# A change to a kernel

A Trainium2 kernel in raw Bass. Each change is traced through the code before it is run; then its result is given, and at the end why.

## The inputs

From the reference program:

~~~python
D_MODEL = 1024
BATCH = 1
SEQ = 256
DEPTH = 2
CHUNK = 64
HEAD_DIM = 64
ATTN_WIDTH = D_MODEL // 2
RWKV_WIDTH = D_MODEL - ATTN_WIDTH
N_Q_HEADS = ATTN_WIDTH // HEAD_DIM
N_KV_HEADS = 2
GQA_GROUP = N_Q_HEADS // N_KV_HEADS
KV_WIDTH = N_KV_HEADS * HEAD_DIM
WINDOW = 128
WINDOW_CHUNKS = WINDOW // CHUNK
N_RWKV_HEADS = RWKV_WIDTH // HEAD_DIM
DECAY_LORA = max(32, int(round(1.8 * D_MODEL ** 0.5 / 32)) * 32)
AAA_LORA = max(32, int(round(1.8 * D_MODEL ** 0.5 / 32)) * 32)
GATE_LORA = max(32, int(round(0.6 * D_MODEL ** 0.8 / 32)) * 32)
RWKV_LNX_EPS = 64e-5
PEER_HEADS = 8
PEER_TOPK = 16
N_SUBKEYS = 128
N_EXPERTS = N_SUBKEYS * N_SUBKEYS
PEER_HALF = 128
PEER_TOKEN_BLOCK = 128
PLE_DIM = 256
NORM_EPS = 1e-6
NEG_INF = -1e30
OFF_Q = 0
OFF_K = OFF_Q + ATTN_WIDTH
OFF_V = OFF_K + KV_WIDTH
OFF_RWKV = OFF_V + KV_WIDTH
RWKV_IN = 3 * RWKV_WIDTH + DECAY_LORA + AAA_LORA + GATE_LORA
IN_WIDTH = OFF_RWKV + RWKV_IN
kernel_name = "hybrid_swa_rwkv7_peer_block"
~~~

The reference program's inputs, by name, type and shape:

~~~text
x: float32 [1, 256, 1024]
p: float32 [2, 1, 256, 256]
norm_mix: float32 [2, 1024]
w_in: float32 [2, 1024, 2592]
b_in: float32 [2, 2592]
attn_sinks: float32 [2, 8]
attn_out_norm: float32 [2, 512]
rwkv_mu: float32 [2, 1824]
rwkv_w0: float32 [2, 512]
rwkv_w_up: float32 [2, 64, 512]
rwkv_a0: float32 [2, 512]
rwkv_a_up: float32 [2, 64, 512]
rwkv_g_up: float32 [2, 160, 512]
rwkv_k_k: float32 [2, 512]
rwkv_k_a: float32 [2, 512]
rwkv_r_k: float32 [2, 8, 64]
rwkv_lnx_w: float32 [2, 512]
rwkv_lnx_b: float32 [2, 512]
w_out: float32 [2, 1024, 1024]
norm_ffn: float32 [2, 1024]
peer_wq: float32 [2, 1024, 2048]
peer_keys: float32 [2, 2, 128, 128]
peer_u: float32 [2, 16384, 1024]
peer_v: float32 [2, 16384, 1024]
norm_ple: float32 [2, 1024]
ple_proj: float32 [2, 256, 1024]
ple_gate: float32 [2, 1024, 1024]
norm_final: float32 [1024]
~~~

## The kernel

This version passes the check below. Parts that the changes do not touch are left out, as marked.

~~~python
from contextlib import ExitStack
import numpy as np
import concourse.bass as bass
from concourse import mybir
F32 = mybir.dt.float32
F32R = mybir.dt.float32r
F16 = mybir.dt.float16
U32 = mybir.dt.uint32
ALU = mybir.AluOpType
ACT = mybir.ActivationFunctionType
AX = mybir.AxisListType
P = 128
# ... lines 13 to 15 left out
CHUNK, HD, NH, NKV = 64, 64, 8, 2
NCHUNK = SEQ // CHUNK
# ... lines 18 to 20 left out
RW_TILES, IN_TILES = 15, 21
# ... lines 22 to 50 left out
K_ID, K_ONES, K_PMASK, K_LMASK, K_EYE, K_RESET, K_DIST0, K_DIST1, K_IOTA, K_IOTA16 = 0, 128, 256, 384, 768, 832, 1088, 1216, 1472, 1600
NCONST = 1616
LEVELS = 6
# ... lines 54 to 59 left out
def half(c):
    return slice(64 * c, 64 * c + 64)
# ... lines 62 to 79 left out
def projection_tile(layer, stage, k):
    slab, first = {"in": (S_IN, 0), "out": (S_OUT, IN_TILES), "wq": (S_WQ, IN_TILES + KT), "ple": (S_PLE, N_PRE)}[stage]
    peer = stage == "ple"
    by_pool = stage == "wq" and k >= WQ_DVE
    low = layer * POOL_ALL + k - WQ_DVE if by_pool else layer * DVE_ALL + first + k + (DVE_U + DVE_V - POOL_WQ) * peer
    return Tile(layer, slab + k // 2, k % 2, layer * N_ALL + first + k + 2 * NSUB * peer, low, by_pool)
def hybrid_encoder(nc, x, w_slabs, peer_slabs, vecs, consts, p_t, g_final, out):
    with ExitStack() as ctx:
        def sem(name):
            return ctx.enter_context(nc.semaphore(name))
# ... lines 90 to 96 left out
        cst = place("cst", 14336, [NCONST])
# ... lines 98 to 113 left out
        fm = place("fm", R + 5904, [RW_TILES, SEQ])
        prods = place("prods", R + 1808, [TB * NH, 4, CHUNK])
        sw = place("sw", M - 16, [4, SEQ])
        csum = place("csum", M + 1008, [4, SEQ])
        wedge = place("wedge", M + 2032, [4, NCHUNK, CHUNK + 1])
# ... lines 119 to 124 left out
        Mone = place("Mone", R + 24064, [TB * NH, CHUNK])
        PX = (place("PX0", M + 4096, [TB * NH, CHUNK]), place("PX1", M + 7168, [TB * NH, CHUNK]))
        X = place("X", R + 9216, [TB * NH, CHUNK])
        XS = place("XS", R + 10240, [TB * NH, CHUNK])
        XT = place("XT", R + 21504, [TB * NH, CHUNK])
# ... lines 130 to 146 left out
        bonus_v = place("bonus_v", R + 18432, [4, SEQ])
# ... lines 148 to 178 left out
        PS = ctx.enter_context(nc.psum_tensor("PS", [P, 8, 512], F32))
        ident = cst[:, K_ID:K_ID + P]
        ones2 = cst[:, K_ONES:K_ONES + P]
        iota = cst[:, K_IOTA:K_IOTA + NSUB]
        iota16 = cst[:, K_IOTA16:K_IOTA16 + TOPK]
        nil = zeros[:].bitcast(F16)[:, 0:P]
        nil512 = nil.unsqueeze(1).broadcast_to([P, 4, P])
# ... lines 186 to 195 left out
        in_x0, in_x1, in_c, in_c2, in_v, in_p, in_g, p_hi, p_lo = (sem(n) for n in ("in_x0", "in_x1", "in_c", "in_c2", "in_v", "in_p", "in_g", "p_hi", "p_lo"))
        filled = [sem(f"filled{i}") for i in range(RING)]
        part_hi, low_dve, low_pool, part_used = (sem(n) for n in ("part_hi", "low_dve", "low_pool", "part_used"))
        zeros_made = sem("zeros_made")
        sumsq, rms, xn_ready, xT_ps, hT_hi, hT_lo = (sem(n) for n in ("sumsq", "rms", "xn_ready", "xT_ps", "hT_hi", "hT_lo"))
        x_ready, out_ps, gate_ps = (sem(n) for n in ("x_ready", "out_ps", "gate_ps"))
        bq_ready, in_evac, mixed = (sem(n) for n in ("bq_ready", "in_evac", "mixed"))
        vtA_ps, vtA_ready, sc_ps, lg_made, nm_ready, p_ready = (sem(n) for n in ("vtA_ps", "vtA_ready", "sc_ps", "lg_made", "nm_ready", "p_ready"))
        pT_ps, pT_ready, pv_ps, ao_ready, ao_ssq, ao_ms, ao_rms, ao_normed, aoT_ps, yTa_hi, yTa_ready = (
            sem(n) for n in ("pT_ps", "pT_ready", "pv_ps", "ao_ready", "ao_ssq", "ao_ms", "ao_rms", "ao_normed", "aoT_ps", "yTa_hi", "yTa_ready"))
        lora_in, lora_ps, gates_ready, g_ready = (sem(n) for n in ("lora_in", "lora_ps", "gates_ready", "g_ready"))
        kk_ready = sem("kk_ready")
        sqk_ready, kss_ps, kss_max, knorm, rn_ps, csum_ready, decay_ready = (
# ... lines 209 to 216 stand in the diff
            sem(n) for n in ("yc_ready", "ysq_ready", "yv_ready", "ystd", "yn_ready", "yT_ps", "yg_ready", "yTr_hi", "yTr_ready"))
        q_ready, psc_ps, psc_ready = (sem(n) for n in ("q_ready", "psc_ps", "psc_ready"))
        bd_ready, bexp_ready, slot_ready, slot_ps, slot_T = (sem(n) for n in ("bd_ready", "bexp_ready", "slot_ready", "slot_ps", "slot_T"))
        parts_made, repeated = sem("parts_made"), sem("repeated")
        is_i2_made, hots_made, spread_ps, gates_summed, gated = (sem(n) for n in ("is_i2_made", "hots_made", "spread_ps", "gates_summed", "gated"))
        ga_ready, w_hi, w_lo, peer_ps = (sem(n) for n in ("ga_ready", "w_hi", "w_lo", "peer_ps"))
        sgm_ready, ple_sum = (sem(n) for n in ("sgm_ready", "ple_sum"))
        out_ready, out_done = sem("out_ready"), sem("out_done")
        dve_step, act_step, pool_step = sem("dve_step"), sem("act_step"), sem("pool_step")
# ... lines 226 to 233 left out
        def _(sp):
            for tb in range(TB):
                sp.dma_start(xres[:, tb], x[:, tb]).then_inc((in_x0, in_x1)[tb], 16)
            sp.dma_start(cst[:, 0:K_PMASK], consts[:, 0:K_PMASK]).then_inc(in_c, 16)
# ... lines 238 to 256 left out
            for L in range(DEPTH):
                for n in range(S_PEER + RING):
# ... lines 259 to 262 left out
                    if L == 0 and n == 1:
                        sp.dma_start(cst[:, K_PMASK:], consts[:, K_PMASK:]).then_inc(in_c2, 16)
# ... lines 265 to 292 left out
        def _(pool):
# ... lines 294 to 303 left out
                    pool.wait_ge(sumsq, TB * r + tb + 1)
                    link(pool.tensor_scalar(rstd[:, tb:tb + 1], ssq[:, tb:tb + 1], EPS, None, ALU.add))
                    pool.tensor_tensor(rstd[:, tb:tb + 1], rstd[:, tb:tb + 1], minus_half, ALU.pow).then_inc(rms, 1)
            for L in range(DEPTH):
                norm(3 * L)
                pool.wait_ge(ao_ms, L + 1)
                pool.tensor_tensor(arstd, assq, minus_half.broadcast_to([P, TB]), ALU.pow).then_inc(ao_rms, 1)
                pool.wait_ge(kss_max, L + 1)
# ... lines 312 to 317 stand in the diff
                    pool.wait_ge(part_hi, tile.count + 1)
                    b = tile.count % DEEP
                    pool.tensor_tensor(low[:, b], raw(tile.slab, tile.half), high[:, b].bitcast(F32), ALU.subtract).then_inc(low_pool, 1)
                def split_tile(half, place, count, j):
                    pool.wait_ge(part_hi, count + 1)
                    b = (c0[L] + j) % DEEP
                    pool.tensor_tensor(low[:, b], ring[:, place, half * D:(half + 1) * D], high[:, b].bitcast(F32), ALU.subtract).then_inc(low_pool, 1)
                with pool.Fori(0, POOL_U // 8) as i:
# ... lines 326 to 330 left out
        def _(act):
# ... lines 332 to 336 left out
            def split(tile):
                if tile.count >= DEEP:
                    act.wait_ge(part_used, tile.count - DEEP + 1)
                act.wait_ge(filled[tile.slab % RING], 16 * fills(tile.layer, tile.slab))
                act.copy(high[:, tile.count % DEEP], raw(tile.slab, tile.half)).then_inc(part_hi, 1)
# ... lines 342 to 355 left out
            for L in range(DEPTH):
                V = vec[:, L]
                def early():
                    if L:
                        for k in range(1, 3):
                            split(projection_tile(L, "in", k))
                    else:
                        split(projection_tile(L, "in", 0))
                        act.wait_ge(in_v, 16)
                norm(3 * L, V[:, C_GMIX:C_GMIX + KT], early)
                for k in range(3 if L else 1, 4):
                    split(projection_tile(L, "in", k))
                if L == 0:
                    act.wait_ge(in_p, 16)
                    act.copy(pTh[:], praw[:]).then_inc(p_hi, 1)
# ... lines 371 to 377 left out
                def evacuate_pT(n):
                    act.wait_ge(pT_ps, 6 * L + n + 1)
                    src = PS[:, PT_BANKS[n]]
                    if n < 2:
                        act.copy(PT0[:, 4 * n:4 * n + 4], src.rearrange("p (a b) -> p a b", a=4)).then_inc(pT_ready, 1)
                    else:
                        act.copy(PT1[:, 2 * (n - 2):2 * (n - 1)], src.rearrange("p (a c b) -> p a c b", a=2, c=2)).then_inc(pT_ready, 1)
                for m in range(IN_TILES):
# ... lines 386 to 395 left out
                    if m + 4 < IN_TILES:
                        split(projection_tile(L, "in", m + 4))
                    if m == 8:
                        act.wait_ge(vtA_ps, L + 1)
                        act.copy(vtA[:], PS[:, 0, 0:TB * P]).then_inc(vtA_ready, 1)
# ... lines 401 to 414 left out
                act.activation(xw_t[0:64], fm[0:64, T_LORA], ACT.Tanh).then_inc(lora_in, 1)
# ... lines 416 to 423 left out
                act.activation(xg_s[:, :, :], fm[:, T_GATE:T_GATE + 2], ACT.Sigmoid).then_inc(lora_in, 1)
# ... lines 425 to 432 left out
                act.copy(gT[:], PS[:, 2:4].rearrange("p a (b c) -> p (a b) c", b=2)).then_inc(g_ready, 1)
                ends = wedge[:, :, :, CHUNK].rearrange("p t c -> p c t")
                act.wait_ge(decay_ready, 2 * L + 1)
                act.copy(wend[0:64], ends[0:64])
                act.copy(wend[64:128, :, 0:2], ends[64:128, :, 2:4])
                act.copy(wend[64:128, :, 2:4], ends[64:128, :, 0:2]).then_inc(wend_ready, 1)
                def token_order(n):
                    act.wait_ge(tok_ps, 2 * (3 * L + n + 1))
                    act.copy((vtok, btok, ktok)[n][:], PS[:, TOK_BANKS[n]:TOK_BANKS[n] + 2]).then_inc(tok_ready, 1)
                token_order(0)
                act.wait_ge(bonus_ps, L + 1)
                act.copy(bonus_v[:], PS[:, 2:4].rearrange("p a (b c) -> p (a b) c", b=2)).then_inc(bonus_ready, 1)
                token_order(1)
                token_order(2)
                for n in range(4, 8):
                    act.wait_ge(prod_ps, 8 * L + n + 1)
                    s = 8 * (n // 2 % 2) + n % 2
# ... lines 450 to 465 stand in the diff
                    act.wait_ge(yc_ready, NCHUNK * L + c + 1)
                    act.activation(quarter(ysq, c), quarter(yc, c), ACT.Square, scale=HD ** -0.5).then_inc(ysq_ready, 1)
                def root(c):
                    act.wait_ge(yv_ready, NCHUNK * L + c + 1)
                    act.activation(gvar[:, 4 * c:4 * c + 4], gvar[:, 4 * c:4 * c + 4], ACT.Sqrt).then_inc(ystd, 1)
                for c in range(NCHUNK):
                    act.wait_ge(sa_ps, 2 * (NCHUNK * L + c + 1))
                    act.copy(sa[:].rearrange("p (a b) d -> p a (b d)", a=2), PS[:, B_SA:B_SA + 2, 0:128]).then_inc(sa_ready, 1)
# ... lines 474 to 478 left out
                    act.copy(quarter(ytok, c).rearrange("p (a b) -> p a b", a=2), PS[:, B_Y:B_Y + 2, 0:128]).then_inc(y_ready, 1)
# ... lines 480 to 482 left out
                for n in range(2):
                    split(projection_tile(L, "out", 4 + n))
                    act.wait_ge(yg_ready, 2 * L + n + 1)
                    act.copy(hTh[:, 4 + 2 * n:6 + 2 * n], ytmp[:, 2 * n:2 * n + 2]).then_inc(yTr_hi, 1)
                for k in range(6, KT):
                    split(projection_tile(L, "out", k))
                for k in range(2):
                    split(projection_tile(L, "wq", k))
                def rest():
                    for k in range(2, 4):
                        split(projection_tile(L, "wq", k))
                norm(3 * L + 1, V[:, C_GFFN:C_GFFN + KT], rest)
                act.activation(stat[:, 152:153], minus_half, ACT.Gelu)
                def split_tile(count, j, place, half, fill):
                    act.wait_ge(part_used, c0[L] + count - DEEP + 1)
                    act.wait_ge(filled[place], fill)
                    act.copy(high[:, (c0[L] + j) % DEEP], ring[:, place, half * D:(half + 1) * D]).then_inc(part_hi, 1)
                def split_u(i, j):
                    split_tile(8 * i + j, j, j // 2 % RING, j % 2, 16 * fills(L, S_PEER + j // 2) + 16 * i)
                def scores_out(m):
                    act.wait_ge(psc_ps, HC * L + m + 1)
                    act.copy(sc[:, :, m], PS[:, m % 4, 0:SEQ].rearrange("p (a b) -> p a b", a=TB)).then_inc(psc_ready, 1)
                for m in range(HC):
                    tile = projection_tile(L, "wq", m)
                    act.wait_ge(part_used, tile.count + 1)
                    act.copy(qT[:, m], PS[:, 4 + m % 4, 0:SEQ]).then_inc(q_ready, 1)
                    if m + 4 < HC:
                        split(projection_tile(L, "wq", m + 4))
# ... lines 511 to 521 left out
                def split_w(s, place, j, v_before):
                    act.wait_ge(part_used, c0[L] + 1 + v_before)
                    act.copy(WH[:, j % 2:j % 2 + 1], GA[:, bass.ds(place, 1)]).then_inc(w_hi, 1)
                g0 = NGROUPS * NQ * L
                def repeat(g, group, b):
# ... lines 527 to 529 left out
                    act.copy(repeats[:, b], decoded[:, :, tokens].unsqueeze(3).broadcast_to([P, 4, GROUP, REP])).then_inc(repeated, 1)
# ... lines 531 to 534 left out
                for e in range(A_EXP, A_LOOP):
                    if e == A_TOP:
                        act.wait_ge(slot_ps, L + 1)
                        act.copy(decoded[:, 0:2], PS[:, 4].rearrange("p (a b) -> p a b", a=2))
# ... lines 539 to 597 left out
                for k in range(4):
                    split(projection_tile(L, "ple", k))
                split(projection_tile(L, "ple", 4))
# ... lines 601 to 604 left out
                for k in range(5, 10):
                    split(projection_tile(L, "ple", k))
                act.activation(ahead, minus_half, ACT.Sigmoid)
                for n in range(4):
                    if n == 2 and L < DEPTH - 1:
                        split(projection_tile(L + 1, "in", 0))
# ... lines 611 to 618 left out
        def _(dve):
# ... lines 620 to 624 left out
            def split(tile):
                dve.wait_ge(part_hi, tile.count + 1)
                b = tile.count % DEEP
                dve.tensor_tensor(low[:, b], raw(tile.slab, tile.half), high[:, b].bitcast(F32), ALU.subtract).then_inc(low_dve, 1)
            def norm(r, gain, meanwhile=None):
                for tb in range(TB):
                    dve.wait_ge(rms, TB * r + tb + 1)
                    dve.tensor_scalar(xn[:, tb], xres[:, tb], rstd[:, tb:tb + 1], None, ALU.mult).then_inc(xn_ready, 1)
# ... lines 633 to 635 left out
            def transposed_lows(r, gain):
                for k in range(KT):
                    dve.wait_ge(hT_hi, KT * r + k // 2 * 2 + 2)
                    dve.scalar_tensor_tensor(hTl[:, k], PS[:, k // 2, (k % 2) * SEQ:(k % 2 + 1) * SEQ], gain[:, k:k + 1],
                                             hTh[:, k].bitcast(F32), ALU.mult, ALU.subtract).then_inc(hT_lo, 1)
            def bc(col, n):
                return col.unsqueeze(2).broadcast_to([P, col.shape[1], n])
            for L in range(DEPTH):
                V = vec[:, L]
                def early():
                    if L:
                        split(projection_tile(L, "in", 1))
                    else:
                        split(projection_tile(L, "in", 0))
                        dve.wait_ge(in_v, 16)
                norm(3 * L, V[:, C_GMIX:C_GMIX + KT], early)
                for k in range(2 if L else 1, 4):
                    split(projection_tile(L, "in", k))
# ... lines 654 to 658 left out
                dve.tensor_scalar(bq8, V[:, C_BIN:C_BIN + T_K], HD ** -0.5, None, ALU.mult).then_inc(bq_ready, 1)
# ... lines 660 to 663 left out
                def logits(tb, h0, h1, banks):
                    nk = P * (tb + 1)
                    dist = cst[:, K_DIST1:K_DIST1 + nk] if tb else cst[:, K_DIST0:K_DIST0 + nk]
                    for h in range(h0, h1):
                        at, per = (h - h0) * nk, 512 // nk
                        src = PS[:, banks[(h - h0) // per], at % 512:at % 512 + nk]
                        ins = dve.scalar_tensor_tensor((lg1 if tb else lg0)[:, h], dist, -SLOPES[h], src, ALU.mult, ALU.add)
                    ins.then_inc(lg_made, 1)
                def maxima(tb):
                    c = slice(tb * NH, (tb + 1) * NH)
                    link(dve.tensor_reduce(amax[:, c], (lg1 if tb else lg0)[:], AX.X, ALU.max))
                    link(dve.tensor_tensor(amax[:, c], amax[:, c], sinks, ALU.max))
                    dve.tensor_scalar(anm[:, c], amax[:, c], -1.0, None, ALU.mult)
                    dve.tensor_tensor(asink[:, c], sinks, amax[:, c], ALU.subtract).then_inc(nm_ready, 1)
                for m in range(IN_TILES):
                    if m + 4 < IN_TILES:
                        split(projection_tile(L, "in", m + 4))
# ... lines 681 to 684 left out
                    link(dve.tensor_tensor(fm[:, n], fpad[:, n, 0:SEQ], fpad[:, n, 1:SEQ + 1], ALU.subtract))
                    ins = dve.scalar_tensor_tensor(fm[:, n], fm[:, n], V[:, C_MU + n:C_MU + n + 1], fpad[:, n, 1:SEQ + 1], ALU.mult, ALU.add)
# ... lines 687 to 701 left out
                    elif m == 16:
                        for tb in range(TB):
                            c = slice(tb * NH, (tb + 1) * NH)
# ... lines 705 to 708 left out
                            dve.tensor_tensor(ao[:, tb].rearrange("p (h d) -> p h d", h=NH),
                                              PS[:, 1 + tb].rearrange("p (h d) -> p h d", h=NH),
                                              bc(aden[:, c], HD), ALU.mult).then_inc(ao_ready, 1)
                    elif m == 18:
                        dve.wait_ge(ao_ssq, TB * (L + 1))
                        dve.tensor_scalar(assq, assq, 1.0 / 512, EPS, ALU.mult, ALU.add).then_inc(ao_ms, 1)
                        dve.wait_ge(ao_rms, L + 1)
                        for tb in range(TB):
                            ins = dve.tensor_scalar(ao[:, tb], ao[:, tb], arstd[:, tb:tb + 1], None, ALU.mult)
                        ins.then_inc(ao_normed, 1)
                for t in range(4):
                    ins = dve.tensor_scalar(kk[:, t], fm[:, 4 + t], V[:, C_KK + t:C_KK + t + 1], None, ALU.mult)
                link(ins)
                dve.tensor_tensor(sqk[:], kk[:], kk[:], ALU.mult).then_inc(sqk_ready, 1)
                dve.memset(wedge[:, :, :, 0:1], 1.0)
                for k in range(4):
                    dve.wait_ge(yTa_hi, 4 * L + k // 2 * 2 + 2)
                    ins = dve.scalar_tensor_tensor(hTl[:, k], PS[:, AOT_BANKS[k // 2], (k % 2) * SEQ:(k % 2 + 1) * SEQ], V[:, C_AN + k:C_AN + k + 1],
                                                   hTh[:, k].bitcast(F32), ALU.mult, ALU.subtract)
# ... lines 728 to 731 left out
                for t in range(4):
                    ins = dve.tensor_tensor_scan(csum[:, t], cst[:, K_RESET:K_RESET + SEQ], sw[:, t], 0.0, ALU.mult, ALU.add)
                ins.then_inc(csum_ready, 1)
                dve.wait_ge(gates_ready, 2 * L + 2)
                for t in range(4):
                    ins = dve.tensor_scalar(kmod[:, t], avec[:, t], 1.0, V[:, C_KA + t:C_KA + t + 1], ALU.subtract, ALU.mult)
                link(ins)
                link(dve.scalar_tensor_tensor(kmod[:], kmod[:], 1.0, fm[:, 4:8], ALU.add, ALU.mult))
                for t in range(4):
                    ins = dve.scalar_tensor_tensor(rkprod[:, t], fm[:, t], V[:, C_RK + t:C_RK + t + 1], kmod[:, t], ALU.mult, ALU.mult)
                ins.then_inc(rk_ready, 1)
                dve.wait_ge(rn_ps, L + 1)
                link(dve.tensor_tensor(kk[:], kk[:], PS[:, 6:8].rearrange("p a (b c) -> p (a b) c", b=2), ALU.mult))
                dve.tensor_tensor(bvec[:], kk[:], avec[:], ALU.mult).then_inc(dve_step, 1)
                steps[0] += 1
                bvec_made = steps[0]
                halves = lambda t: t[:].rearrange("p a (b c s) -> p (a b) c s", b=TB, c=2)
                edges = wedge[:].rearrange("p t (b c) s -> p (t b) c s", b=TB)
                arv = ar[:].rearrange("p a b q (c s) -> p (a b) q c s", c=2)
                dve.wait_ge(decay_ready, 2 * L + 1)
                dve.scalar_tensor_tensor(arv[:, :, 0], halves(kk), -1.0, edges[:, :, :, 0:CHUNK], ALU.mult, ALU.mult)
                dve.wait_ge(dve_step, bvec_made)
                dve.wait_ge(decay_ready, 2 * (L + 1))
                dve.tensor_tensor(bt[:], bvec[:], winv[:], ALU.mult).then_inc(bkt_ready, 1)
# ... lines 756 to 762 stand in the diff
                    dve.wait_ge(prod_ps, 8 * L + n + 1)
                    s, q = 8 * (n // 2 % 2) + n % 2, n // 4
                    dve.tensor_tensor(prods[:, s:s + 7:2, 2 * q:2 * q + 2].rearrange("p s j b -> p s (j b)"),
                                      PS[:, PROD_BANKS[n]].rearrange("p (s b) -> p s b", s=4), pm, ALU.mult).then_inc(prod_ready, 1)
                first_mask = cst[:, K_LMASK:K_LMASK + CHUNK].unsqueeze(1).broadcast_to([P, 8, CHUNK])
                product(0)
# ... lines 769 to 775 stand in the diff
                        product(2)
                    dve.wait_ge(dve_step, steps[0])
                    dve.tensor_tensor(XT[:, sets], Mone[:, sets], first_mask, ALU.mult).then_inc(xm_ready, 2)
                    if g == 0:
                        product(3)
                pair = lambda v, g: v[:, 4 * g:4 * g + 8].rearrange("p (a b) c -> p a (b c)", a=2)
                def second_copies(lv):
                    dve.wait_ge(xs_ps, 4 * ((LEVELS - 1) * L + lv) + 4)
                    dve.tensor_copy(pair(XS, 2), PS[:, 6:8, 0:4 * CHUNK]).then_inc(xs_made, 2)
                second_copies(0)
                for lv in range(1, LEVELS):
                    mask = cst[:, K_LMASK + lv * CHUNK:K_LMASK + (lv + 1) * CHUNK].unsqueeze(1).broadcast_to([P, 4, CHUNK])
                    for g in range(4):
# ... lines 789 to 805 stand in the diff
                def group_norm(c, part):
                    cs = slice(4 * c, 4 * c + 4)
                    y4, yc4, ysq4 = (v[:, c // 2, (c % 2) * 256:(c % 2 + 1) * 256].rearrange("p (h d) -> p h d", h=4) for v in (ytok, yc, ysq))
                    if part == 0:
                        dve.wait_ge(y_ready, NCHUNK * L + c + 1)
                        link(dve.tensor_reduce(gmean[:, cs], y4, AX.X, ALU.add))
                        link(dve.tensor_scalar(gmean[:, cs], gmean[:, cs], -1.0 / HD, None, ALU.mult))
                        dve.tensor_tensor(yc4, y4, bc(gmean[:, cs], HD), ALU.add).then_inc(yc_ready, 1)
                    elif part == 1:
                        dve.wait_ge(ysq_ready, NCHUNK * L + c + 1)
                        link(dve.tensor_reduce(gvar[:, cs], ysq4, AX.X, ALU.add))
                        dve.tensor_scalar(gvar[:, cs], gvar[:, cs], LNX_EPS, None, ALU.add).then_inc(yv_ready, 1)
                    else:
                        dve.wait_ge(ystd, NCHUNK * L + c + 1)
                        link(dve.reciprocal(gvar[:, cs], gvar[:, cs]))
                        dve.tensor_tensor(yc4, yc4, bc(gvar[:, cs], HD), ALU.mult).then_inc(yn_ready, 1)
                dve.wait_ge(wend_ready, L + 1)
                for c in range(NCHUNK):
                    dve.wait_ge(rhs_ps, 2 * (NCHUNK * L + c + 1))
                    dve.tensor_copy(rhs[:].rearrange("p (a b) d -> p a (b d)", a=2), PS[:, B_RHS:B_RHS + 2, 0:128]).then_inc(rhs_ready, 1)
                    if c == 0:
                        split(projection_tile(L, "out", LEVELS - 3))
                    if c >= 1:
                        group_norm(c - 1, 0)
                    if c >= 2:
                        group_norm(c - 2, 1)
                    if c == NCHUNK - 1:
                        break
                    dve.wait_ge(st_ps, 2 * ((NCHUNK - 1) * L + c + 1))
                    pairs = lambda v: v.rearrange("p (a b) d -> p a b d", a=2)
                    state = pairs(ST[:, c % 2])
                    gain = PS[:, B_ST:B_ST + 2, 0:128].rearrange("p a (b d) -> p a b d", b=2)
                    decay = wend[:, c].rearrange("p (a b) -> p a b", a=2).unsqueeze(3).broadcast_to([P, 2, 2, HD])
                    if c:
                        link(dve.tensor_tensor(state, pairs(ST[:, (c - 1) % 2]), gain, ALU.add))
                        dve.tensor_tensor(state, state, decay, ALU.mult).then_inc(st_ready, 1)
                    else:
                        dve.tensor_tensor(state, gain, decay, ALU.mult).then_inc(st_ready, 1)
# ... lines 844 to 852 left out
                for n in range(2):
                    ts = slice(2 * n, 2 * n + 2)
                    for t in range(2 * n, 2 * n + 2):
                        ins = dve.tensor_scalar(ytmp[:, t].rearrange("p (b c s) -> p b c s", b=TB, c=2),
                                                PS[:, 4:6, t * P:(t + 1) * P].rearrange("p c (b s) -> p b c s", b=TB),
                                                V[:, C_LNW + t:C_LNW + t + 1], V[:, C_LNB + t:C_LNB + t + 1], ALU.mult, ALU.add)
                    link(ins)
                    link(dve.tensor_tensor(ytmp[:, ts], ytmp[:, ts], bonus_v[:, ts], ALU.add))
                    dve.tensor_tensor(ytmp[:, ts], ytmp[:, ts], gT[:, ts], ALU.mult).then_inc(yg_ready, 1)
                    if n == 0:
                        split(projection_tile(L, "out", 4))
                for n in range(2):
                    dve.wait_ge(yTr_hi, 2 * L + n + 1)
                    ks = slice(4 + 2 * n, 6 + 2 * n)
                    dve.tensor_tensor(hTl[:, ks], ytmp[:, 2 * n:2 * n + 2], hTh[:, ks].bitcast(F32), ALU.subtract).then_inc(yTr_ready, 1)
                for k in range(5, KT):
                    split(projection_tile(L, "out", k))
                for k in range(2):
                    split(projection_tile(L, "wq", k))
                for n in range(4):
                    s = slice((n % 2) * 512, (n % 2 + 1) * 512)
# ... lines 874 to 881 left out
                norm(3 * L + 1, V[:, C_GFFN:C_GFFN + KT], lambda: split(projection_tile(L, "wq", 2)))
                split(projection_tile(L, "wq", 3))
# ... lines 884 to 887 left out
                def top16(rows, values, vals, idx):
                    first, second = slice(0, 8), slice(8, 16)
# ... lines 890 to 906 left out
                for tb in range(TB):
# ... lines 908 to 910 left out
                    link(dve.tensor_tensor(cand[:].rearrange("p h (a b) -> p h a b", a=TOPK),
                                           tv[:, :, 0].unsqueeze(3).broadcast_to([P, PH, TOPK, TOPK]),
                                           tv[:, :, 1].unsqueeze(2).broadcast_to([P, PH, TOPK, TOPK]), ALU.add))
                    top16(PH, lambda r: cand[:, r], lambda r, k: bestv[:, r, k], lambda r, k: bestc[:, r, k])
                    s3 = slot[:, 2, tb].rearrange("p (a b) -> p a b", a=PH)
                    dve.tensor_tensor(s3, bestv[:], bestv[:, :, 0:1].broadcast_to([P, PH, TOPK]), ALU.subtract).then_inc(bd_ready, 1)
# ... lines 917 to 920 left out
                    for c in range(2):
                        link(dve.tensor_tensor(onehot[:], bestf[:, c].unsqueeze(3).broadcast_to([P, PH, TOPK, TOPK]),
                                               iota16.unsqueeze(1).unsqueeze(1).broadcast_to([P, PH, TOPK, TOPK]), ALU.is_equal))
                        link(dve.tensor_tensor(picked[:], onehot[:], tf[:, :, c].unsqueeze(2).broadcast_to([P, PH, TOPK, TOPK]), ALU.mult))
# ... lines 925 to 929 left out
                dve.tensor_tensor(s3, s3, bc(gsum, TOPK), ALU.mult).then_inc(slot_ready, 1)
# ... lines 931 to 934 left out
                def one_hots(g, b, chunk):
# ... lines 936 to 940 left out
                    dve.tensor_tensor(is_i2[:, b, :, 0:width].rearrange("p t (a c) -> p t a c", c=REP),
                                      iotas[:, start // REP:(start + width) // REP].unsqueeze(1).broadcast_to([P, GROUP, width // REP, REP]),
                                      repeats[:, b, 1].unsqueeze(2).broadcast_to([P, GROUP, width // REP, REP]), ALU.is_equal).then_inc(is_i2_made, 1)
                    dve.tensor_tensor(hot1[:, b].rearrange("p t (a c) -> p t a c", c=REP),
                                      iotas.unsqueeze(1).broadcast_to([P, GROUP, NSUB // REP, REP]),
                                      repeats[:, b, 0].unsqueeze(2).broadcast_to([P, GROUP, NSUB // REP, REP]), ALU.is_equal)
                    dve.wait_ge(is_i2_made, g0 + 1 + g)
                    dve.tensor_tensor(hot2[:, b, :, :, 0:width].rearrange("p q t (a c) -> p q t a c", c=REP),
                                      is_i2[:, b, :, 0:width].rearrange("p t (a c) -> p t a c", c=REP).unsqueeze(1).broadcast_to([P, 2, GROUP, width // REP, REP]),
                                      repeats[:, b, 2:4].unsqueeze(3).broadcast_to([P, 2, GROUP, width // REP, REP]), ALU.mult).then_inc(hots_made, 1)
                def apply_gates(g, group, b, chunk):
                    start, width = place_of(STARTS[chunk]), WIDTHS[chunk]
                    acts = GA[:, start:start + width, bass.ds(GROUP * group, GROUP)]
                    if chunk == 1:
                        dve.wait_ge(gates_summed, NGROUPS * (L - 1) + 1 + g)
                        dve.scalar_tensor_tensor(acts, acts, 1 / GATE_UP, gate_sum[:], ALU.mult, ALU.mult).then_inc(gated, 1)
                    else:
                        dve.wait_ge(spread_ps, g0 + 1 + g)
                        dve.scalar_tensor_tensor(acts, acts, 1 / GATE_UP, PS[:, 4 + b, 0:GROUP * width].rearrange("p (t i) -> p i t", t=GROUP), ALU.mult, ALU.mult).then_inc(gated, 1)
# ... lines 960 to 1048 left out
            for tb in range(TB):
                dve.wait_ge(rms, TB * 3 * DEPTH + tb + 1)
                dve.scalar_tensor_tensor(obuf[:, tb], xres[:, tb], rstd[:, tb:tb + 1], gfin[:], ALU.mult, ALU.mult).then_inc(out_ready, 1)
        @block.tensor
        def _(pe):
            mm = pe.matmul
# ... lines 1055 to 1070 left out
            def channel_rows(tile, dst, norm=None):
                pe.wait_ge(low_pool if tile.by_pool else low_dve, tile.low + 1)
                b, n = tile.count % DEEP, 0
                for k in range(KT):
# ... lines 1075 to 1077 left out
                    for w, h in ((high, hTh), (high, hTl), (low, hTh)):
                        ins = mm(dst, w[:, b, ks], h[:, k], start=n == 0, stop=n == 3 * KT - 1)
                        n += 1
                ins.then_inc(part_used, 1)
            def token_rows(L, stage, k0, hi, lo, ktiles, bank0, norm=None, first=True, last=True):
                for k in range(ktiles):
# ... lines 1084 to 1088 left out
                    for tb in range(TB):
                        for c, (h, w) in enumerate(((hi, high), (hi, low), (lo, high))):
                            for s in range(2):
                                ins = mm(PS[:, bank0 + 2 * tb + s], h[:, k, tb * P:(tb + 1) * P], w[:, b, s * 512:(s + 1) * 512],
                                         start=first and k == 0 and c == 0, stop=last and k == ktiles - 1 and c == 2)
                    ins.then_inc(part_used, 1)
            def block_after_block(L, stage, k0, hi, lo, done):
                tiles = [projection_tile(L, stage, k0 + k) for k in range(2)]
                pe.wait_ge(low_dve, tiles[1].low + 1)
                for n in range(4):
                    rows, cols = slice(n // 2 * P, (n // 2 + 1) * P), slice(n % 2 * 512, (n % 2 + 1) * 512)
                    for k, tile in enumerate(tiles):
                        b = tile.count % DEEP
                        mm(PS[:, n], hi[:, k, rows], high[:, b, cols], start=False, stop=False)
                        mm(PS[:, n], hi[:, k, rows], low[:, b, cols], start=False, stop=False)
                        ins = mm(PS[:, n], lo[:, k, rows], high[:, b, cols], start=False, stop=k == 1)
# ... lines 1105 to 1111 left out
            for L in range(DEPTH):
                V = vec[:, L]
                norm(3 * L)
                def scores(tb, h0, h1, banks):
                    nk = P * (tb + 1)
                    for h in range(h0, h1):
                        r = slice(64 * (h // 4), 64 * (h // 4) + 64)
                        at, per = (h - h0) * nk, 512 // nk
                        ins = mm(PS[:, banks[(h - h0) // per], at % 512:at % 512 + nk], aT[r, h % 4, tb * P:(tb + 1) * P], aT[r, T_K, 0:nk],
# ... lines 1121 to 1138 left out
                for m in range(IN_TILES):
# ... lines 1140 to 1160 left out
                    elif m == 16:
                        for tb in range(TB):
                            pe.wait_ge(pT_ready, 6 * L + (6 if tb else 3))
                            for h in range(NH):
                                for s in range(tb + 1):
                                    ins = mm(PS[:, 1 + tb, h * HD:(h + 1) * HD], PT1[:, h, s] if tb else PT0[:, h],
# ... lines 1167 to 1180 left out
                for t in range(4):
                    ins = mm(PS[:, 4 + t // 2, (t % 2) * SEQ:(t % 2 + 1) * SEQ], w[64:128, t * P:(t + 1) * P], fm[64:128, T_LORA], start=True, stop=True)
                ins.then_inc(lora_ps, 1)
                pe.wait_ge(lora_in, 2 * L + 1)
                for t in range(4):
                    ins = mm(PS[:, t // 2, (t % 2) * SEQ:(t % 2 + 1) * SEQ], w[0:64, t * P:(t + 1) * P], xw_t[0:64], start=True, stop=True)
                ins.then_inc(lora_ps, 1)
                pe.wait_ge(sqk_ready, L + 1)
                for tb in range(TB):
                    for t in range(4):
                        o = tb * NH + 2 * t
                        ins = mm(PS[:, 6, o:o + 2], sqk[:, t, tb * P:(tb + 1) * P], ones2[:, 0:P:HD], start=True, stop=True)
# ... lines 1193 to 1196 left out
                for t in range(4):
                    for n in range(2):
                        at = 512 * (n + 1) + t * P
                        ins = mm(PS[:, 2 + t // 2, (t % 2) * SEQ:(t % 2 + 1) * SEQ], w[:, at:at + P], xg_s[:, n], start=n == 0, stop=n == 1)
                ins.then_inc(lora_ps, 1)
                for tb in range(TB):
                    pe.wait_ge(knorm, TB * L + tb + 1)
                    for t in range(4):
                        o, at = tb * NH + 2 * t, (t % 2) * SEQ + tb * P
                        for e in range(2):
                            ins = mm(PS[half(e), 6 + t // 2, at:at + P], knrm[:, o + e:o + e + 1].broadcast_to([P, HD]), ident, start=True, stop=True)
                ins.then_inc(rn_ps, 1)
                def token_order(n, src):
                    for c in range(NCHUNK):
                        for h in range(NH):
                            o, r = c // 2 * 256 + h // 2 * HD, half(h % 2)
                            ins = mm(PS[half(side(h, c)), TOK_BANKS[n] + h % 2, o:o + HD], src[r, h // 2, 64 * c:64 * c + 64], ident[r, r], start=True, stop=True)
# ... lines 1214 to 1216 left out
                token_order(0, fm[:, 8:12])
                pe.wait_ge(rk_ready, L + 1)
                pe.wait_ge(g_ready, L + 1)
                for n in range(2):
                    ins = mm(PS[:, 2 + n], ones2, rkprod[:, 2 * n:2 * n + 2].rearrange("p a b -> p (a b)"), start=True, stop=True)
# ... lines 1222 to 1225 left out
                def chunk_products(q, u):
                    for i in range(4):
                        for odd, c in ((0, 0), (1, 0), (0, 1), (1, 1)):
                            h, r = 2 * i + odd, half(odd)
                            ins = mm(PS[half(side(h, c)), PROD_BANKS[4 * q + 2 * u + odd], i * P:(i + 1) * P],
                                     (bt, kt)[q][r, i, u * P + 64 * c:u * P + 64 * c + 64], ar[r, i, u, :, half(c)], start=True, stop=True)
                            if i == 3 and c == 1:
                                ins.then_inc(prod_ps, 1)
# ... lines 1234 to 1236 left out
                pe.wait_ge(bonus_ready, L + 1)
# ... lines 1238 to 1244 left out
                def columns(s):
                    return slice(CHUNK * (s % 4), CHUNK * (s % 4 + 1))
                def scan(bank, c, left, right, start, stop, done=None):
                    for n, h in enumerate(SCAN_ORDER):
                        o = (skewed(h) % 2) * HD
                        out = half(h % 2) if bank == B_ST else half(side(h, c))
                        ins = mm(PS[out, bank + skewed(h) // 2, o:o + HD], left(h), right(h), start=start and h // 2 % 2 == 0, stop=stop,
# ... lines 1252 to 1256 left out
                product = lambda q, c: lambda h: prods[at(h, c), c // 2 * NH + h, q]
# ... lines 1258 to 1263 left out
                    scan(B_ST, c, token(ktok, c), token(vtok, c), True, False)
                ends_group = lambda g, s, c: (s, c) in ((4 * g + 3, 1), (4 * g + 7, 0))
                x0 = 4 * (LEVELS - 1) * L
                def level_product(i):
                    for g in (0, 2):
                        pe.wait_ge(x_made, 4 * i + (x0 + g + 2))
                        mm(PS[:, g, 0:CHUNK], nil, nil[:, 0:CHUNK], start=True, stop=True)
                        for s, c in two_groups(g):
# ... lines 1272 to 1279 stand in the diff
                        if ends_group(g, s, c):
                            ins.then_inc(x_ps, 1)
                        ins = mm(PS[half(1 - c), 4 + s // 4, columns(s)], ident[half(c), half(c)], XT[half(c), s], start=True, stop=True)
                        if ends_group(g, s, c):
                            ins.then_inc(xs_ps, 1)
# ... lines 1285 to 1292 stand in the diff
                            o = half(1 - c)
                            ins = mm(PS[half(c), s // 4, columns(s)], XS[o, s], PX[L][o, s], start=True, stop=True)
                            if ends_group(g, s, c):
                                ins.then_inc(x_ps, 1)
                            ins = mm(PS[o, 4 + s // 4, columns(s)], PX[L][o, s], XS[o, s], start=True, stop=True)
# ... lines 1298 to 1304 stand in the diff
                for g in (0, 2):
                    pe.wait_ge(px_ready, x0 + 4 * (LEVELS - 2) + g + 2)
                    for s, c in two_groups(g):
                        ins = mm(PS[half(c), s // 4, columns(s)], PX[L][half(1 - c), s], XS[half(1 - c), s], start=True, stop=True)
                        if ends_group(g, s, c):
                            ins.then_inc(xpt_ps, 1)
                pe.wait_ge(xm_ready, 8 * (L + 1))
                for c in range(NCHUNK):
# ... lines 1313 to 1328 left out
                def transpose_y(tb, done=None):
                    pe.wait_ge(yn_ready, NCHUNK * L + 2 * tb + 2)
                    for h in (0, 2, 4, 6, 1, 3, 5, 7):
                        for c in (2 * tb, 2 * tb + 1):
                            r, t = half(side(h, c)), h // 2
                            o = (c % 2) * 256 + skewed(h) * HD
                            ins = mm(PS[half(h % 2), 4 + c % 2, t * P + tb * CHUNK:t * P + (tb + 1) * CHUNK], yc[r, tb, o:o + HD], ident[r, r], start=True, stop=True)
# ... lines 1336 to 1348 left out
                def key_scores(m):
# ... lines 1350 to 1353 left out
                    for tb in range(TB):
                        ins = mm(PS[:, m % 4, tb * P:(tb + 1) * P], qT[:, m, tb * P:(tb + 1) * P], keys, start=True, stop=True)
# ... lines 1356 to 1364 left out
                for n in range(4):
                    mm(PS[:, n].rearrange("p (a b) -> p a b", a=4), nil, nil512, start=True, stop=False, skip_group_check=True)
                g0 = NGROUPS * NQ * L
                def hidden(e, j, b, second=False, by_dve=False):
# ... lines 1369 to 1377 left out
                    for k in range(KT):
                        ks = slice(k * P, (k + 1) * P)
                        for u, h in ((high, hTh), (high, hTl), (low, hTh)):
                            ins = mm(PS[:, 6 + j % 2, 0:SEQ], u[:, b, ks], h[:, k], start=n == 0, stop=n == 3 * KT - 1)
                            n += 1
                    ins.then_inc(part_used, 1)
                def spread(g, b, chunk):
# ... lines 1385 to 1388 left out
                    for t in range(GROUP):
                        if chunk == 1:
                            at = 2 * t * width
                            ins = mm(PS[:, 4 + b, at:at + 2 * width], hot1[:, b, t], hot2[:, b, :, t, 0:width], start=True, stop=True)
                            continue
                        for part in range(2):
                            ins = mm(PS[:, 4 + b, t * width:(t + 1) * width], hot1[:, b, t], hot2[:, b, part, t, 0:width], start=part == 0, stop=part == 1)
                    ins.then_inc(spread_ps, 1)
                def spend(e, j, b, low_sem, low_count):
# ... lines 1398 to 1400 left out
                    for tb in range(TB):
                        for w, v in ((WH, high), (WH, low), (WL, high)):
                            for s in range(2):
                                ins = mm(PS[:, 2 * tb + s], w[:, j % 2, tb * P:(tb + 1) * P], v[:, b, s * 512:(s + 1) * 512],
# ... lines 1405 to 1444 left out
                for n in range(4):
                    ins = mm(PS[:, n].rearrange("p (a b) -> p a b", a=4), nil, nil512, start=False, stop=True, skip_group_check=True)
# ... lines 1447 to 1457 left out
def shape_constants():
# ... lines 1459 to 1461 left out
    row, col = s % CHUNK, np.arange(CHUNK)[None, :]
    c[:, K_ID:K_ID + P] = s == t
    c[:, K_ONES:K_ONES + P] = s // HD == t // HD
    c[:, K_PMASK:K_PMASK + CHUNK] = row < col
    c[:, K_PMASK + CHUNK:K_PMASK + 2 * CHUNK] = row <= col
    for lv in range(LEVELS):
        bs, bt = row >> lv, col >> lv
        if lv:
            bs, bt = bt, bs
        c[:, K_LMASK + lv * CHUNK:K_LMASK + (lv + 1) * CHUNK] = (bt % 2 == 1) & (bs == bt - 1) | (row == col)
    c[:, K_EYE:K_EYE + CHUNK] = row == col
    c[:, K_RESET:K_RESET + SEQ] = np.arange(SEQ)[None, :] % CHUNK != 0
    for k0, q0, nk in ((K_DIST0, 0, P), (K_DIST1, P, 2 * P)):
        q, key = q0 + i[:, None], np.arange(nk)[None, :]
        back = q // CHUNK - key // CHUNK
# ... lines 1477 to 1499 left out
    for L in range(DEPTH):
# ... lines 1501 to 1539 left out
~~~

## The check

Each version is built for the chip and then run in the instruction-level simulator with its race detector on. The run must end, and the outputs must be finite and agree with the reference within bounds. A version can fail by a data race, a semaphore race, a deadlock, NaN or inf, wrong values, a read of memory that it has not written, or a refusal by the build. The simulator fills memory that was never written with NaN and refuses most reads of bytes that still belong to an earlier tile.

## Change 1, to the kernel above

~~~diff
--- before.py
+++ after.py
@@ -209,8 +209,8 @@
             sem(n) for n in ("sqk_ready", "kss_ps", "kss_max", "knorm", "rn_ps", "csum_ready", "decay_ready"))
         rk_ready, bonus_ps, bonus_ready, bkt_ready, tok_ps, tok_ready = (
             sem(n) for n in ("rk_ready", "bonus_ps", "bonus_ready", "bkt_ready", "tok_ps", "tok_ready"))
-        prod_ps, prod_ready, prod_raw, m_ps, xm_ready, px_ready, xpt_ps, x_ps, x_made, xs_ps, xs_made = (
-            sem(n) for n in ("prod_ps", "prod_ready", "prod_raw", "m_ps", "xm_ready", "px_ready", "xpt_ps", "x_ps", "x_made", "xs_ps", "xs_made"))
+        prod_ps, prod_ready, prod_raw, kprod_ready, m_ps, xm_ready, px_ready, xpt_ps, x_ps, x_made, xs_ps, xs_made = (
+            sem(n) for n in ("prod_ps", "prod_ready", "prod_raw", "kprod_ready", "m_ps", "xm_ready", "px_ready", "xpt_ps", "x_ps", "x_made", "xs_ps", "xs_made"))
         rhs_ps, rhs_ready, sa_ps, sa_ready, y_ps, y_ready, st_ps, st_ready, wend_ready = (
             sem(n) for n in ("rhs_ps", "rhs_ready", "sa_ps", "sa_ready", "y_ps", "y_ready", "st_ps", "st_ready", "wend_ready"))
         yc_ready, ysq_ready, yv_ready, ystd, yn_ready, yT_ps, yg_ready, yTr_hi, yTr_ready = (
@@ -312,6 +312,11 @@
                 for tb in range(TB):
                     c = slice(tb * NH, (tb + 1) * NH)
                     pool.tensor_tensor(knrm[:, c], knrm[:, c], minus_half.broadcast_to([P, NH]), ALU.pow).then_inc(knorm, 1)
+                pool.wait_ge(prod_raw, 4 * (L + 1))
+                for n in range(2):
+                    k_part = prods[:, 8 * n:8 * n + 8, 2:4].rearrange("p s j b -> p s (j b)")
+                    pm8 = cst[:, K_PMASK:K_PMASK + 2 * CHUNK].unsqueeze(1).broadcast_to([P, 8, 2 * CHUNK])
+                    pool.tensor_tensor(k_part, k_part, pm8, ALU.mult).then_inc(kprod_ready, 1)
                 norm(3 * L + 1)
                 for k in range(WQ_DVE, HC):
                     tile = projection_tile(L, "wq", k)
@@ -450,16 +455,18 @@
                     act.copy(prods[:, s:s + 7:2, 2:4].rearrange("p s j b -> p s (j b)"),
                              PS[:, PROD_BANKS[n]].rearrange("p (s b) -> p s b", s=4)).then_inc(prod_raw, 1)
                 pair = lambda v, g: v[:, 4 * g:4 * g + 8].rearrange("p (a b) c -> p a (b c)", a=2)
+                def second_copies(n0):
+                    act.wait_ge(xs_ps, n0 + 2)
+                    act.copy(pair(XS, 0), PS[:, 4:6, 0:4 * CHUNK]).then_inc(xs_made, 2)
                 for lv in range(LEVELS - 1):
                     n0 = 4 * ((LEVELS - 1) * L + lv)
                     for g in (0, 2):
                         act.wait_ge(x_ps, n0 + g + 2)
                         act.copy(pair(X, g), PS[:, g:g + 2, 0:4 * CHUNK]).then_inc(x_made, 2)
                         if g == 0:
-                            act.wait_ge(xs_ps, n0 + 2)
-                            act.copy(pair(XS, 0), PS[:, 4:6, 0:4 * CHUNK]).then_inc(xs_made, 2)
-                    if lv:
-                        split(projection_tile(L, "out", lv - 1))
+                            second_copies(n0)
+                    if lv < 4:
+                        split(projection_tile(L, "out", lv))
                 act.activation(ahead, zeros[:, 0:1], ACT.Sqrt)
                 quarter = lambda v, c: v[:, c // 2, (c % 2) * 256:(c % 2 + 1) * 256]
                 def square(c):
@@ -756,7 +763,6 @@
                 dve.tensor_tensor(arv[:, :, 1], fm[:, 0:4].rearrange("p a (b c s) -> p (a b) c s", b=TB, c=2), edges[:, :, :, 1:], ALU.mult).then_inc(bkt_ready, 1)
                 dve.tensor_tensor(kt[:], kmod[:], winv[:], ALU.mult).then_inc(bkt_ready, 1)
                 pm = cst[:, K_PMASK:K_PMASK + 2 * CHUNK].unsqueeze(1).broadcast_to([P, 4, 2 * CHUNK])
-                pm8 = cst[:, K_PMASK:K_PMASK + 2 * CHUNK].unsqueeze(1).broadcast_to([P, 8, 2 * CHUNK])
                 eye = cst[:, K_EYE:K_EYE + CHUNK].unsqueeze(1).broadcast_to([P, 8, CHUNK])
                 four = lambda a: a.rearrange("p (a b) -> p a b", a=4)
                 def product(n):
@@ -769,7 +775,7 @@
                 product(1)
                 for g in range(2):
                     sets = slice(8 * g, 8 * g + 8)
-                    dve.wait_ge(prod_ready, 6 * L + 2 * g + 2)
+                    dve.wait_ge(prod_ready, 4 * L + 2 * g + 2)
                     dve.tensor_tensor(Mone[:, sets], prods[:, sets, 0], eye, ALU.add).then_inc(dve_step, 1)
                     steps[0] += 1
                     if g == 0:
@@ -789,17 +795,12 @@
                         dve.wait_ge(m_ps, 4 * ((LEVELS - 1) * L + lv - 1) + (g // 2 * 2 + 2))
                         dve.tensor_tensor(PX[L][:, 4 * g:4 * g + 4], four(PS[:, g, 0:4 * CHUNK]), mask, ALU.mult).then_inc(px_ready, 1)
                     if lv < LEVELS - 1:
+                        if lv < 4:
+                            split(projection_tile(L, "out", lv - 1))
+                        else:
+                            dve.wait_ge(bonus_ready, L + 1)
+                            dve.tensor_tensor(bonus_v[:], bonus_v[:], fm[:, 8:12], ALU.mult)
                         second_copies(lv)
-                    if lv in (1, 3):
-                        sets = slice(4 * (lv - 1), 4 * (lv - 1) + 8)
-                        dve.wait_ge(prod_raw, 4 * (L + 1))
-                        k_part = prods[:, sets, 2:4].rearrange("p s j b -> p s (j b)")
-                        dve.tensor_tensor(k_part, k_part, pm8, ALU.mult).then_inc(prod_ready, 1)
-                    if lv == 2:
-                        dve.wait_ge(bonus_ready, L + 1)
-                        dve.tensor_tensor(bonus_v[:], bonus_v[:], fm[:, 8:12], ALU.mult)
-                    if 2 <= lv < LEVELS - 1:
-                        split(projection_tile(L, "out", lv - 2))
                 for g in range(4):
                     dve.wait_ge(xpt_ps, 4 * L + (g // 2 * 2 + 2))
                     dve.tensor_copy(XT[:, 4 * g:4 * g + 4], four(PS[:, g, 0:4 * CHUNK])).then_inc(xm_ready, 1)
@@ -1272,8 +1273,8 @@
                             ins = mm(PS[half(1 - c), s // 4, columns(s)], Mone[half(c), s], X[half(c), s], start=True, stop=True)
                             if ends_group(g, s, c):
                                 ins.then_inc(m_ps, 1)
-                pe.wait_ge(prod_raw, 4 * (L + 1))
                 for g in (0, 2):
+                    pe.wait_ge(prod_raw, 4 * L + g + 2)
                     pe.wait_ge(xm_ready, 8 * L + g + 2)
                     for s, c in two_groups(g):
                         ins = mm(PS[half(c), s // 4, columns(s)], XT[half(c), s], ident[half(c), half(c)], start=True, stop=True)
@@ -1285,8 +1286,6 @@
                 with pe.Fori(0, LEVELS - 2) as i:
                     level_product(i)
                     for g in (0, 2):
-                        pe.wait_ge(xs_made, 4 * i + (x0 + g + 2))
-                        mm(PS[:, 4 + g, 0:CHUNK], nil, nil[:, 0:CHUNK], start=True, stop=True)
                         pe.wait_ge(px_ready, 4 * i + (x0 + g + 2))
                         mm(PS[:, g, 0:CHUNK], nil, nil[:, 0:CHUNK], start=True, stop=True)
                         for s, c in two_groups(g):
@@ -1298,7 +1297,8 @@
                             if ends_group(g, s, c):
                                 ins.then_inc(xs_ps, 1)
                 level_product(LEVELS - 2)
-                pe.wait_ge(prod_ready, 6 * (L + 1))
+                pe.wait_ge(prod_ready, 4 * (L + 1))
+                pe.wait_ge(kprod_ready, 2 * (L + 1))
                 pe.wait_ge(xs_made, x0 + 4 * (LEVELS - 1))
                 values(0)
                 new_state(0)
~~~

### Trace

1. The hunks, in diff order.
 - Semaphores: `kprod_ready` is added.
 - Pool: after `knorm`, a wait on `prod_raw`, then two in-place multiplies of `prods[:, 8n:8n+8, 2:4]` by `pm8`, each raising `kprod_ready`.
 - ACT: `second_copies` is factored out. The "out" splits move from tile `lv - 1` at lv 1..4 to tile `lv` at lv 0..3.
 - DVE: `pm8` and the two k masks go. The `prod_ready` waits use 4L instead of 6L. Splits move to lv 1..3, and the `bonus_v` multiply moves to lv 4, before `second_copies(lv)`.
 - PE: the `prod_raw` wait becomes `4 * L + g + 2` per group pair. The `xs_made` wait and its dummy matmul leave the level loop. The last waits become `prod_ready` 4(L+1) plus `kprod_ready` 2(L+1).

2. Pool operands. `prods` is [16, 4, 64], so `k_part` is [128, 8, 128], and `pm8` is 128 columns broadcast to 8. Everything is fp32 SBUF with no PSUM, which GpSimd may touch. Input and output cover the same partitions, so each Q7 core reads only its own 16 partitions; the Trainium skill's "GPSIMD Engine Reference" warns about reads of another core's partitions in consecutive Pool instructions. The two instructions also touch disjoint sets (0..7 and 8..15).

3. Who writes `k_part` first? ACT, for n=4..7, with s = 0, 1, 8, 9 and stride 2: sets 0,2,4,6; 1,3,5,7; 8,10,12,14; 9,..,15. Each raises `prod_raw` by 1, so 4 per layer. Pool waits for 4 at L=0 and 8 at L=1. All sixteen sets are present before either multiply.

4. Does Pool see the mask constants? `cst[:, K_PMASK:]` arrives under `in_c2`, and no new Pool wait names it. DVE reads `K_RESET`, in the same DMA, for `csum` long before `bkt_ready`, so an `in_c2` wait on DVE must stand in left-out lines. The chain is then DVE → `bkt_ready` → PE products → `prod_ps` → ACT → `prod_raw` → Pool. It orders the mask read, given that DVE wait, which is not printed.

5. Can Pool's wait hang? The products need `knorm` (through `rn_ps`, `kk` and `bvec`), and Pool raises it before the new wait. ACT's `prod_raw` copies need token and bonus matmuls, none of which uses a later Pool result in the printed lines. `norm(3 * L + 1)` follows and feeds work after the scan, which itself comes after the masks. No cycle.

6. Counts of `prod_ready`. DVE now increments only in `product(0..3)`: 4 per layer. For g=0, L=0 the wait is 2, after products 0 and 1. For g=1 it is 4, after products 2 and 3, both issued in the g==0 body. At L=1 the waits are 6 and 8. PE waits 4 then 8 at the end, and `kprod_ready` 2 then 4 from Pool alone. Every printed count is reachable and exact.

7. Is anything lost when PE reads the k part? `values(0)` and `new_state(0)` follow both waits. `new_state` may use only tokens, while the `product` lambda reads `prods[..., q]` later in PE order. Overwriting of `prods` in the next layer comes behind PE results. Pool's write is ordered before those by `kprod_ready`.

8. The removed `xs_made` wait is the sharpest question. PE in iteration i reads XS sets 0..7 in g=0 and 8..15 in g=2, and overwrites banks 4..7. Who guarantees the copies?
 Sets 0..7, from banks 4 and 5: ACT issues X copy g=0 (`x_made`+2), then `second_copies(n0)`, then X copy g=2 (`x_made`+2). `level_product(i)` for g=2 waits `x_made >= 4i + x0 + 4`. At i=0, L=0 that is 4, reachable only after the second X copy. The skill's TensorE page calls ACT and DVE strict FIFO, so the XS copy between them is complete. PE passed that wait before the second half of the iteration.

9. Sets 8..15, banks 6 and 7: DVE `second_copies(0)` stands ahead of the lv loop, and `second_copies(lv)` ends iteration lv. PX for lv=i+1 follows it on DVE. PE waits `px_ready >= 4i + x0 + 2` for g=0 and +4 for g=2. For i=0 these are 2 and 4, raised by PX writes after `second_copies(0)`. For i=2 they are 10 and 12, after `second_copies(2)`. For i=3, 14 and 16, after `second_copies(3)`. Both the XS data and the bank reads are covered.

10. Reverse direction: ACT overwrites XS only after `xs_ps >= n0 + 2`, and DVE after +4, unchanged. The last copy (level 4) is awaited by `xs_made` at `x0 + 20`, giving 20 and 40, before the final XS product. Ten increments of 2 per layer total 20.

11. Did the removed dummy matter for data? It wrote bank 4+g columns 0..63 with start=True, and the real products there are also start=True. `px_ready` keeps its own dummy on bank g. Bank 4+g's older writes, whatever row tile made them, were already drained by an evacuating copy. No value depended on it.

12. PE's earlier start: for g=0, banks 0,1,4,5 are written after `prod_raw` 4L+2 (n=4,5 read out) and `xm_ready` 8L+2. Could ACT still be reading n=6 or 7 there? `PROD_BANKS` is left out. `xm_ready` 8L+2 already precedes `product(3)` in the passing code, so bank n=3 must lie in {2,3,6,7}, and a pairing (2,3),(6,7) against (0,1),(4,5) would match the new counts. That is plausible but not shown. This stays the open place. For g=2 the wait is 4L+4, all copies done. ACT's token reads precede n=4 and are covered.

13. Splits. ACT handles tiles 0,1,2,3 at lv 0..3, then 4 and 5 as before. Tile 3 needs `part_used >= 25-DEEP`. Four tiles are split ahead at the layer start, so DEEP is at least 4 and the need is at most 21 at L=0, met by the in stage. DVE handles 0,1,2 at lv 1..3 and `LEVELS - 3` = 3 at c==0: each once, in order.
 At lv=1 DVE waits `part_hi` for tile 0, issued by ACT after level 0 copies. These need only `x_ps`/`xs_ps` already produced before `m_ps` of level 0. No cycle; lv=3 with tile 2 is the same.

14. `bonus_v` at lv 4 reads `fm[:, 8:12]` at R+7952..R+8976. X begins at R+9216, XS at R+10240, and prods ends at R+5904, so the intervening printed writes miss it. Its later read in `ytmp` follows a PE round trip: `xs_made` at lv 4 comes after it, PE waits for that, and DVE then waits for `rhs_ps`.

15. Weighing. Counts, deadlock chains, mask loading and XS ordering hold. The riskiest new access is PE's unguarded XS read, closed by ACT's `x_made` for g=2 and DVE's `px_ready` after `second_copies`. The remaining doubt is the unseen `PROD_BANKS` under `pe.wait_ge(prod_raw, 4 * L + g + 2)`, where a mismatch would be a PSUM race. The forecast is a pass.

Verdict before the run: it passes the check (chance of passing: 86 in 100).

### Result

The version passed the check. It also gave the right result on a Trainium2 chip.

## Why change 1 passed

A near version failed with a data race:

~~~text
RaceCondition: Single-core race (core 0)
READ(XS_83) without proper synchronization with prior op WRITE(XS_83) which is Activation instruction #113, but this READ is only synchronized with Activation instructions through #112.
Prior Instruction I-1237 : ACT TensorCopy out=[dt.float32@XS_83_set:[[1024, 128], [1, 512]]] in=[dt.float32@PS_set+2048:[[4096, 128], [512, 2], [1, 256]]]  update:S[xs_made]+=2
Current Instruction I-9582 :  PE Matmult out=[dt.float32@PS_set:[[4096, 64], [1, 64]]] in=[dt.float32@PX0_80_set+65536:[[1024, 64], [1, 64]], dt.float32@XS_83_set+65536:[[1024, 64], [1, 64]]] start_tensor_calc=True stop_tensor_calc=True tile_size=(64, 64) tile_position=(64, 0) 
~~~

From that version to this one:

~~~diff
--- before.py
+++ after.py
@@ -464,8 +464,6 @@
                         act.wait_ge(x_ps, n0 + g + 2)
                         act.copy(pair(X, g), PS[:, g:g + 2, 0:4 * CHUNK]).then_inc(x_made, 2)
-                        if g == 0 and lv:
+                        if g == 0:
                             second_copies(n0)
-                    if lv == 0:
-                        second_copies(n0)
                     if lv < 4:
                         split(projection_tile(L, "out", lv))
@@ -798,5 +796,9 @@
                         dve.tensor_tensor(PX[L][:, 4 * g:4 * g + 4], four(PS[:, g, 0:4 * CHUNK]), mask, ALU.mult).then_inc(px_ready, 1)
                     if lv < LEVELS - 1:
-                        split(projection_tile(L, "out", lv - 1))
+                        if lv < 4:
+                            split(projection_tile(L, "out", lv - 1))
+                        else:
+                            dve.wait_ge(bonus_ready, L + 1)
+                            dve.tensor_tensor(bonus_v[:], bonus_v[:], fm[:, 8:12], ALU.mult)
                         second_copies(lv)
                 for g in range(4):
@@ -824,6 +826,5 @@
                     dve.tensor_copy(rhs[:].rearrange("p (a b) d -> p a (b d)", a=2), PS[:, B_RHS:B_RHS + 2, 0:128]).then_inc(rhs_ready, 1)
                     if c == 0:
-                        dve.wait_ge(bonus_ready, L + 1)
-                        dve.tensor_tensor(bonus_v[:], bonus_v[:], fm[:, 8:12], ALU.mult)
+                        split(projection_tile(L, "out", LEVELS - 3))
                     if c >= 1:
                         group_norm(c - 1, 0)
~~~

The easiest place to break is the squaring loop on PE. It reads `XS` and no longer waits on `xs_made`. For sets 0..7, what remains is the wait in `level_product`, `x_made >= 4 * i + (x0 + g + 2)`, which for L=0, i=0, g=2 is 4. ACT issues the X copy for g=0, then `second_copies(n0)`, then the X copy for g=2 that brings `x_made` to 4. A count of 4 therefore also covers the `XS` copy. The line that keeps this right is `second_copies(n0)` under `if g == 0:`.

The near version called it at lv 0 after both X copies. Its message shows the gap: the read is ordered only through ACT instruction #112, likely the g=2 X copy, while #113 (I-1237) writes `XS_83` from `PS_set+2048`, which is bank 4. The reader, I-9582, uses `PX0` and writes bank 0. It is the first squaring product, and its other wait, `px_ready`, orders only DVE.

Sets 8..15 are copied by DVE. `second_copies(0)` stands before the PX writes of lv=1, and each `second_copies(lv)` before those of lv+1, so `px_ready` covers them.

The rule, that a later compute instruction's increment on one in-order engine covers its earlier compute, comes from the message's "only synchronized ... through #112". The skill's strict FIFO statement for ACT and DVE agrees.

The trace in hindsight. Steps 8 and 9 decided it, and the near version's message confirms the ordering that step 8 relied on. Recounted: `x_made` 4 at i=0; `px_ready` 2 and 4, 10 and 12, 14 and 16; `xs_made` 20 and 40; `prod_ready` waits 2 and 4, then 6 and 8; `fm[:, 8:12]` at R+7952 to R+8976. Step 4 rested on an unprinted DVE wait for `in_c2`, step 12 on the unprinted `PROD_BANKS`, and step 13 on a guess about `DEEP`. The pass settles the first two for the checker: no race was found on the masks or those banks. The chip's right result is consistent with this but does not prove every ordering.

To carry over. When a wait is removed because another semaphore is thought to cover it, check for every level, the first included, that the producing engine issues the covered write before the increment the consumer still waits for.
